# A change to a kernel

A Trainium2 kernel in Tile. Each change is traced through the code before it is run; then its result is given, and at the end why.

## The inputs

From the reference program:

~~~python
D_MODEL = 1024
BATCH = 1
SEQ = 2048
DEPTH = 1
MIX_WIDTH = D_MODEL
DA_HEADS = 4
DA_QK_DIM = 64
DA_V_DIM = 2 * DA_QK_DIM
DA_WIDTH = DA_HEADS * DA_V_DIM
GLA_HEADS = 4
GLA_V_DIM = 64
GLA_K_DIM = GLA_V_DIM // 2
GLA_WIDTH = GLA_HEADS * GLA_V_DIM
GLA_GATE_RANK = 16
GLA_GATE_NORM = 16.0
GLA_CHUNK = 64
POOL_WINDOWS = (2, 4, 8, 16)
POOL_GROUPS = 4
POOL_WIDTH = MIX_WIDTH - DA_WIDTH - GLA_WIDTH
POOL_GROUP_DIM = POOL_WIDTH // POOL_GROUPS
DA_Q_COLS = DA_HEADS * 2 * DA_QK_DIM
DA_K_COLS = DA_HEADS * 2 * DA_QK_DIM
DA_V_COLS = DA_WIDTH
GLA_Q_COLS = GLA_HEADS * GLA_K_DIM
GLA_K_COLS = GLA_HEADS * GLA_K_DIM
GLA_V_COLS = GLA_WIDTH
GLA_R_COLS = GLA_WIDTH
IN_SIZES = (DA_Q_COLS, DA_K_COLS, DA_V_COLS, GLA_Q_COLS, GLA_K_COLS, GLA_V_COLS, GLA_GATE_RANK, GLA_R_COLS, POOL_WIDTH)
IN_TOTAL = sum(IN_SIZES)
FFN_HIDDEN = -(-8 * D_MODEL // (3 * 256)) * 256
REL_BUCKETS = 32
REL_MAX_DIST = 128
Q_BLOCK = 128
EPS = 1e-6
_drawn_inputs = setup_inputs
def setup_inputs(seed: int = 0) -> dict:
    key = jax.random.key(seed)
    ks = jax.random.split(key, 18)
    f32 = jnp.float32
    def nrm(k, shape, scale):
        return jax.random.normal(k, shape, f32) * scale
    def gain(k, shape):
        return 1.0 + 0.1 * jax.random.normal(k, shape, f32)
    return {
        'x': nrm(ks[0], (BATCH, SEQ, D_MODEL), 1.0),
        'attn_norm_g': gain(ks[1], (DEPTH, D_MODEL)),
        'w_in': nrm(ks[2], (DEPTH, D_MODEL, IN_TOTAL), D_MODEL ** -0.5),
        'q_norm_g': gain(ks[3], (DEPTH, DA_QK_DIM)),
        'k_norm_g': gain(ks[4], (DEPTH, DA_QK_DIM)),
        'lambda_vecs': nrm(ks[5], (DEPTH, 4, DA_QK_DIM), 0.1),
        'da_subln_g': gain(ks[6], (DEPTH, DA_V_DIM)),
        'rel_bias': nrm(ks[7], (REL_BUCKETS, DA_HEADS), 0.5),
        'gla_gate_w': nrm(ks[8], (DEPTH, GLA_GATE_RANK, GLA_HEADS * GLA_K_DIM), GLA_GATE_RANK ** -0.5),
        'gla_gate_b': nrm(ks[9], (DEPTH, GLA_HEADS * GLA_K_DIM), 0.1),
        'gla_norm_g': gain(ks[10], (DEPTH, GLA_V_DIM)),
        'pool_w': nrm(ks[11], (DEPTH, POOL_GROUPS, POOL_GROUP_DIM, POOL_GROUP_DIM), POOL_GROUP_DIM ** -0.5),
        'pool_scale': gain(ks[12], (DEPTH, POOL_WIDTH)),
        'w_out': nrm(ks[13], (DEPTH, MIX_WIDTH, D_MODEL), MIX_WIDTH ** -0.5),
        'ffn_norm_g': gain(ks[14], (DEPTH, D_MODEL)),
        'w_gate': nrm(ks[15], (DEPTH, D_MODEL, FFN_HIDDEN), D_MODEL ** -0.5),
        'w_up': nrm(ks[16], (DEPTH, D_MODEL, FFN_HIDDEN), D_MODEL ** -0.5),
        'w_down': nrm(ks[17], (DEPTH, FFN_HIDDEN, D_MODEL), FFN_HIDDEN ** -0.5),
    }
def setup_inputs(seed=0):
    import zlib
    import numpy as np
    out = dict(_drawn_inputs(seed))
    spreads = {}
    factors = {'gla_gate_b': 4.29}
    for name, (base, spread) in spreads.items():
        noise = np.random.default_rng([zlib.crc32(name.encode()), seed]).standard_normal(out[name].shape)
        drawn = base * np.exp(spread * noise) if base else spread * noise
        out[name] = jnp.asarray(drawn.astype(out[name].dtype))
    for name, factor in factors.items():
        out[name] = (out[name] * factor).astype(out[name].dtype)
    return out
~~~

## The kernel

This version passes the check below. Parts that the changes do not touch are left out, as marked.

~~~python
import math
import numpy as np
import concourse.bass as bass
import concourse.bacc as bacc
from concourse import mybir
from concourse.bass_utils import run_bass_kernel_spmd
from concourse.masks import make_identity
from concourse.tile import TileContext
F32 = mybir.dt.float32
R = mybir.dt.float32r
AF = mybir.ActivationFunctionType
ALU = mybir.AluOpType
PSUM = bass.MemoryType.PSUM
DRAM = bass.MemoryType.DRAM
P = 128
S = 2048
D = 1024
KT = D // P
BLK = 512
NB = S // BLK
HALF = 2 * BLK
NF = 2816 // P
EPS = 1e-6
NEG = -1e30
WINS = (2, 4, 8, 16)
GS = 2
def build(nc, tc, A):
    V, G, ACT, PE, DMA = nc.vector, nc.gpsimd, nc.scalar, nc.tensor, nc.sync
    def f(ap):
        return ap.bitcast(F32)
# ... lines 31 to 33 left out
    cp = root.enter_context(tc.tile_pool(name="cp", bufs=1))
    dp = root.enter_context(tc.tile_pool(name="dp", bufs=1, space=DRAM))
    ps = root.enter_context(tc.tile_pool(name="ps", bufs=4, space=PSUM))
    def pA(n="pA"):
        return ps.tile([P, BLK], F32, tag="A", name=n, bufs=4)
    def pB(n="pB"):
        return ps.tile([P, BLK], F32, tag="B", name=n, bufs=3)
    def pC(n="pC"):
        return ps.tile([P, BLK], F32, tag="C", name=n, bufs=1)
    def mm3(out, pairs, start=True, stop=True):
        n = len(pairs)
        for i, (l, r) in enumerate(pairs):
            PE.matmul(out, l, r, start=start and i == 0, stop=stop and i == n - 1)
    tp0 = ExitStack()
    tp = tp0.enter_context(tc.tile_pool(name="tp", bufs=1))
    def const(name, shape, dt=F32, pool=None):
        return (pool or cp).tile(shape, dt, name=name, tag=name)
    ident = const("ident", [P, P])
# ... lines 52 to 57 left out
    bo64 = const("bo64", [P, P], R)
# ... lines 59 to 70 left out
    def load(name, src, shape, pool=None):
        t = const(name, shape, pool=pool)
        DMA.dma_start(t, src)
        return t
    gA = load("gA", A["attn_g"], [P, KT])
    gF = load("gF", A["ffn_g"], [P, KT])
    qg = load("qg", A["qg"], [P, 1])
    kg = load("kg", A["kg"], [P, 1])
    sg = load("sg", A["sg"], [P, 1])
    glag = load("glag", A["glag"], [P, 1])
    psc = load("psc", A["pscale"], [P, 2])
    gb = load("gb", A["gate_b"], [P, 1])
    winv = load("winv", A["winv"], [P, 2])
    rc16 = load("rc16", A["rc16"], [P, 2, 16])
    smask = load("smask", A["smask"], [P, BLK])
    cmask = load("cmask", A["cmask"], [P, BLK])
    gw2 = load("gw2", A["gw2"], [32, P])
# ... lines 88 to 112 left out
    for h in range(4):
        rb = tp.tile([33, P], F32, name="rb", tag="rb", bufs=1)
        V.tensor_copy(rb, relt[:, h:h + 1].to_broadcast([33, P]))
        pt = pB()
        PE.matmul(pt[:, :384], rb, oneh, start=True, stop=True)
        rows = tp.tile([P, 384], F32, name="rows", tag="rows", bufs=1)
        V.tensor_copy(rows, pt[:, :384])
        td = dp.tile([P * 384], F32, name=f"td{h}", tag=f"td{h}")
        DMA.dma_start(td.rearrange("(p c) -> p c", p=P), rows)
        src = td[127:127 + 383 * P].rearrange("(p c) -> p c", c=383)[:, 0:256]
        DMA.dma_start(biasT[:, h, :], src)
    pwH = const("pwH", [P, 2, P], R)
    pwL = const("pwL", [P, 2, P], R)
# ... lines 126 to 131 left out
    V.tensor_tensor(pwL, pw, f(pwH), op=ALU.subtract)
    tp0.close()
    def dt_(name, shape, dt):
        return dp.tile(shape, dt, name=name, tag=name)
    qd = [[dt_(f"qd{h}_{b}", [2, P, BLK], F32) for b in range(NB)] for h in range(4)]
    kd = [[dt_(f"kd{h}_{b}", [2, P, BLK], F32) for b in range(NB)] for h in range(4)]
    vd = [[dt_(f"vd{h}_{b}", [2, P, 4, P], F32) for b in range(NB)] for h in range(4)]
    gd = [[dt_(f"gd{i}_{b}", [P, BLK], F32) for b in range(NB)] for i in range(4)]
    gvd = [dt_(f"gvd{b}", [2, P, 4, 256], F32) for b in range(NB)]
    lrd = [dt_(f"lrd{b}", [32, BLK], F32) for b in range(NB)]
    mixd = [[dt_(f"mix{i}_{b}", [P, BLK], F32) for b in range(NB)] for i in range(8)]
    def rsq(wp, ms, out, n=BLK, nb=1, e=eps):
        ln = wp.tile([P, BLK], F32, name="ln", tag="ln", bufs=nb)
        ACT.activation(ln[:, :n], ms, AF.Ln, bias=e)
        y0 = wp.tile([P, BLK], F32, name="y0", tag="y0", bufs=nb)
        ACT.activation(y0[:, :n], ln[:, :n], AF.Exp, scale=-0.5)
        y2 = wp.tile([P, BLK], F32, name="y2", tag="y2", bufs=nb)
        ACT.activation(y2[:, :n], y0[:, :n], AF.Square)
        V.scalar_tensor_tensor(y2[:, :n], ms, e, y2[:, :n], ALU.add, ALU.mult)
        V.scalar_tensor_tensor(out, y2[:, :n], -3.0, y0[:, :n], ALU.add, ALU.mult)
    def meansq(wp, sq, ones, n=BLK, nb=1, close=True):
        sH = wp.tile([P, BLK], R, name="sH", tag="sH", bufs=nb)
        sL = wp.tile([P, BLK], R, name="sL", tag="sL", bufs=nb)
        ACT.copy(sH[:, :n], sq)
        G.tensor_tensor(sL[:, :n], sq, f(sH[:, :n]), op=ALU.subtract)
        ms = pB("ms")
        mm3(ms[:, :n], [(ones, sH[:, :n]), (ones, sL[:, :n])], stop=close)
        return ms[:, :n]
    p1 = ExitStack()
    wp = p1.enter_context(tc.tile_pool(name="p1w", bufs=2))
    def W(shape, tag, dt=F32, bufs=2):
        return wp.tile(shape, dt, name=tag, tag=tag, bufs=bufs)
    def wload(src, n=P):
        raw = W([P, KT * P // n, n], "wraw", bufs=2)
        DMA.dma_start(raw, src)
        wH = W([P, KT * P // n, n], "wH", R, bufs=3)
        wL = W([P, KT * P // n, n], "wL", R, bufs=3)
        ACT.copy(wH, raw)
        G.tensor_tensor(wL, raw, f(wH), op=ALU.subtract)
        return wH, wL
    halo = wp.tile([P, 2, 16], F32, name="halo", tag="halo", bufs=1)
    V.memset(halo, 0.0)
    def norm_in(b, hH, hL, rb, rn):
        acc = W([P, BLK], "acc", bufs=1)
        for kt in range(KT):
            xt = W([P, BLK], "xt", bufs=3)
            DMA.dma_start(xt, A["xT"][kt, :, b * BLK:(b + 1) * BLK])
            ACT.activation(hH[:, kt, :], xt, AF.Copy, scale=gA[:, kt:kt + 1])
            V.scalar_tensor_tensor(hL[:, kt, :], xt, gA[:, kt:kt + 1], f(hH[:, kt, :]), ALU.mult, ALU.subtract)
            if kt == 0:
                ACT.activation(acc, xt, AF.Square)
            else:
                sq = W([P, BLK], "sqx", bufs=2)
                ACT.activation(sq, xt, AF.Square)
                G.tensor_tensor(acc, acc, sq, op=ALU.add)
        ms = meansq(wp, acc, o1024)
        rsq(wp, ms, rb)
        V.tensor_scalar(rb, rb, -0.5, None, op0=ALU.mult)
        pt = pB("rnT")
        for j in range(4):
            PE.transpose(pt[:, 32 * j:32 * j + 32], rb[0:32, j * P:(j + 1) * P], ident[0:32, 0:32])
        V.tensor_copy(rn, pt[:, :P].rearrange("p (j c) -> p j c", c=32)[:, :, 0])
    def proj(out, wH, wL, hH, hL, kw=slice(0, P)):
        prs = []
        for kt in range(KT):
            prs += [(wH[:, kt, :], hH[:, kt, :]), (wH[:, kt, :], hL[:, kt, :]), (wL[:, kt, :], hH[:, kt, :])]
        mm3(out, prs)
    def in_proj_half(half):
        bl = [2 * half, 2 * half + 1]
        hn, rbs, rns = {}, {}, {}
        for b in bl:
            hH = W([P, KT, BLK], "hH", R)
            hL = W([P, KT, BLK], "hL", R)
            rb = W([P, BLK], "rb")
            rn = W([P, 4], "rn")
            norm_in(b, hH, hL, rb, rn)
            hn[b] = (hH, hL)
            rbs[b], rns[b] = rb, rn
        for c in range(3):
            vw = [wload(A["w_v"][c, q], 256) for q in range(2)]
            for b in bl:
                hH, hL = hn[b]
                oH = W([P, 4, 256], "voH", R, bufs=2)
                oL = W([P, 4, 256], "voL", R, bufs=2)
                for j in range(4):
                    pt = pA()
                    prs = []
                    tk = slice(j * P, (j + 1) * P)
                    for kt in range(KT):
                        vH, vL = vw[kt // 4]
                        k4 = kt % 4
                        prs += [(hH[:, kt, tk], vH[:, k4, :]), (hH[:, kt, tk], vL[:, k4, :]), (hL[:, kt, tk], vH[:, k4, :])]
                    mm3(pt[:, :256], prs)
                    sc = rns[b][:, j:j + 1]
                    ACT.activation(oH[:, j, :], pt[:, :256], AF.Copy, scale=sc)
                    V.scalar_tensor_tensor(oL[:, j, :], pt[:, :256], sc, f(oH[:, j, :]), ALU.mult, ALU.subtract)
                if c < 2:
                    for i in range(2):
                        DMA.dma_start(vd[2 * c + i][b][0], f(oH[:, :, i * P:(i + 1) * P]))
                        DMA.dma_start(vd[2 * c + i][b][1], f(oL[:, :, i * P:(i + 1) * P]))
                else:
                    DMA.dma_start(gvd[b][0], f(oH))
                    DMA.dma_start(gvd[b][1], f(oL))
        for e in range(8):
            wH, wL = wload(A["w_e"][e])
            for b in bl:
                pt = pA()
                proj(pt, wH, wL, *hn[b])
                qs = W([P, BLK], "qs")
                V.tensor_tensor(qs, pt, rbs[b], op=ALU.mult)
                sq = W([P, BLK], "sqq", bufs=1)
                ACT.activation(sq, qs, AF.Square)
                ms = meansq(wp, sq, bo64)
                y = W([P, BLK], "yq", bufs=1)
                rsq(wp, ms, y)
                V.scalar_tensor_tensor(qs, qs, qg if e < 4 else kg, y, ALU.mult, ALU.mult)
                qH = W([P, BLK], "qH", R)
                qL = W([P, BLK], "qL", R)
                ACT.copy(qH, qs)
                G.tensor_tensor(qL, qs, f(qH), op=ALU.subtract)
                dst = (qd if e < 4 else kd)[e % 4][b]
                DMA.dma_start(dst[0], f(qH))
                DMA.dma_start(dst[1], f(qL))
        for i in range(2):
            wH, wL = wload(A["w_e"][12 + i])
            for b in bl:
                pt = pA()
                proj(pt, wH, wL, *hn[b])
                u = W([P, 16 + BLK], "pu", bufs=2)
                V.tensor_copy(u[:, 0:16], halo[:, i, :])
                V.tensor_tensor(u[:, 16:], pt, rbs[b], op=ALU.mult)
                V.tensor_copy(halo[:, i, :], u[:, BLK:BLK + 16])
                n = BLK + 16
                cur, lo, w = u, 0, 1
                sums = {}
                while w < WINS[2 * i + 1]:
                    s = W([P, BLK + 16], "ws%d" % (w if w < 4 else w // 4), bufs=1)
                    lo = lo + w
                    G.tensor_tensor(s[:, lo:], cur[:, lo:], cur[:, lo - w:n - w], op=ALU.add)
                    cur, w = s, 2 * w
                    sums[w] = s
                po = W([P, BLK], "sqq", bufs=1)
                for j in range(2):
                    r = slice(64 * j, 64 * j + 64)
                    s = sums[WINS[2 * i + j]]
                    V.scalar_tensor_tensor(po[r, :], s[r, 16:], winv[r, i:i + 1], u[r, 16:], ALU.mult, ALU.subtract)
                    if b == 0:
                        V.tensor_tensor(po[r, :16], s[r, 16:32], rc16[r, i, :], op=ALU.mult)
                        V.tensor_tensor(po[r, :16], po[r, :16], u[r, 16:32], op=ALU.subtract)
                pH = W([P, BLK], "qH", R)
                pL = W([P, BLK], "qL", R)
                ACT.copy(pH, po)
                G.tensor_tensor(pL, po, f(pH), op=ALU.subtract)
                pt = pB()
                mm3(pt, [(pwH[:, i, :], pH), (pwH[:, i, :], pL), (pwL[:, i, :], pH)])
                co = W([P, BLK], "qs", bufs=2)
                V.tensor_scalar(co, pt, psc[:, i:i + 1], None, op0=ALU.mult)
                DMA.dma_start(mixd[6 + i][b], co)
        for i in range(4):
            wH, wL = wload(A["w_e"][8 + i])
            for b in bl:
                pt = pA()
                proj(pt, wH, wL, *hn[b])
                r = W([P, BLK], "qs")
                V.tensor_tensor(r, pt, rbs[b], op=ALU.mult)
                DMA.dma_start(gd[i][b], r)
        raw = W([P, KT, P], "wraw", bufs=2)
        DMA.dma_start(raw[:, :, :16], A["w_lr"])
        lrw = W([P, KT, P], "wH", R, bufs=3)
        V.memset(f(lrw), 0.0)
        ACT.copy(lrw[:, :, 0:16], raw[:, :, 0:16])
        V.tensor_tensor(lrw[:, :, 16:32], raw[:, :, 0:16], f(lrw[:, :, 0:16]), op=ALU.subtract)
        for b in bl:
            pt = pA()
            prs = []
            for kt in range(KT):
                prs += [(lrw[:, kt, :], hn[b][0][:, kt, :]), (lrw[:, kt, :], hn[b][1][:, kt, :])]
            mm3(pt, prs)
            lr = W([P, BLK], "qs")
            V.tensor_tensor(lr[0:32, :], pt[0:32, :], rbs[b][0:32, :], op=ALU.mult)
            DMA.dma_start(lrd[b], lr[0:32, :])
    def gla(wp):
        def W(shape, tag, dt=F32, bufs=1):
            return wp.tile(shape, dt, name=tag, tag=tag, bufs=bufs)
        def logsig(z, out):
            az = W([P, BLK], "az")
            ACT.activation(az, z, AF.Abs)
            ACT.activation(az, az, AF.Exp, scale=-1.0)
            ACT.activation(az, az, AF.Ln, bias=1.0)
            V.scalar_tensor_tensor(out, z, 0.0, az, ALU.min, ALU.subtract)
# ... lines 322 to 329 left out
        for b in range(NB):
            gl = []
            for i in range(4):
                t = W([P, BLK], "g%d" % i)
                DMA.dma_start(t, gd[i][b])
                gl.append(t)
            gq, gk, r0, r1 = gl
            lr = W([32, BLK], "lr")
            DMA.dma_start(lr, lrd[b])
            gvH = W([P, 4, 256], "gvH", R)
            gvL = W([P, 4, 256], "gvL", R)
            DMA.dma_start(f(gvH), gvd[b][0])
            DMA.dma_start(f(gvL), gvd[b][1])
            pz = pB()
            PE.matmul(pz, gw2, lr, start=True, stop=True)
            z = W([P, BLK], "z")
            V.tensor_scalar(z, pz, gb, None, op0=ALU.add)
            logsig(z, z)
            bc = W([P, BLK], "bc")
            V.tensor_tensor_scan(bc, smask, z, 0.0, op0=ALU.mult, op1=ALU.add)
            eb = W([P, BLK], "eb")
            ACT.activation(eb, bc, AF.Exp, scale=1.0 / 16)
            ki = W([P, BLK], "ki")
            ACT.activation(ki, bc, AF.Exp, scale=-1.0 / 16)
            ke = W([P, BLK], "ke")
            b3 = bc.rearrange("p (c t) -> p c t", t=64)
            V.tensor_tensor(ke.rearrange("p (c t) -> p c t", t=64), b3[:, :, 63:64].to_broadcast([P, 8, 64]), b3, op=ALU.subtract)
            ACT.activation(ke, ke, AF.Exp, scale=1.0 / 16)
# ... lines 358 to 360 left out
            qdH = W([P, BLK], "qdH", R)
            qdL = W([P, BLK], "qdL", R)
            ACT.copy(qdH, gq)
            G.tensor_tensor(qdL, gq, f(qdH), op=ALU.subtract)
            kiH = W([P, BLK], "kiH", R)
            kiL = W([P, BLK], "kiL", R)
            ACT.copy(kiH, ki)
            G.tensor_tensor(kiL, ki, f(kiH), op=ALU.subtract)
            yield
            ob = W([P, 2, BLK], "ob")
            for j in range(4):
# ... lines 372 to 384 left out
                pt = pB()
# ... lines 386 to 388 left out
                V.tensor_tensor(at, pt, cmask, op=ALU.mult)
# ... lines 390 to 393 left out
                po = pC()
# ... lines 395 to 399 left out
                for c in range(2):
                    ch = 2 * j + c
                    tc_ = slice(j * P + c * 64, j * P + c * 64 + 64)
# ... lines 403 to 406 left out
                    for pr in range(2):
                        vs = slice(P * pr, P * pr + P)
                        for d_ in range(2):
                            c0 = 256 * pr + P * d_ + 64 * c
                            last = c == 1 and pr == 1 and d_ == 1
                            mm3(po[:, c0:c0 + 64], [(stH[:, vs], qdH[:, tc_]), (stH[:, vs], qdL[:, tc_]), (stL[:, vs], qdH[:, tc_])],
                                start=False, stop=last)
# ... lines 414 to 418 left out
                po4 = po.rearrange("p (a d t) -> p a d t", a=2, d=2)
# ... lines 420 to 423 left out
            for i, r in ((0, r0), (1, r1)):
                ls = W([P, BLK], "z")
# ... lines 426 to 429 left out
                ACT.activation(sq, ob[:, i, :], AF.Square)
                ms = meansq(wp, sq, bo64)
                y = W([P, BLK], "yq")
                rsq(wp, ms, y)
                V.scalar_tensor_tensor(y, ob[:, i, :], glag, y, ALU.mult, ALU.mult)
                G.tensor_tensor(y, y, r, op=ALU.mult)
                DMA.dma_start(mixd[4 + i][b], y)
            yield
    def attention(ap, half, kb):
        def T(shape, tag, dt=F32, bufs=2):
            return ap.tile(shape, dt, name=tag, tag=tag, bufs=bufs)
        nk = HALF * (half + 1)
        for h in range(4):
            K = T([P, 2, nk], "K", R, bufs=kb)
            VV = T([P, 2, nk // P, P], "VV", R, bufs=kb)
# ... lines 445 to 448 left out
            for qb in (2 * half, 2 * half + 1):
                Q = T([P, 4, BLK], "Q", R, bufs=2)
# ... lines 451 to 514 left out
    def p2_half(wp, half):
        def T(shape, tag, dt=F32, bufs=2):
            return wp.tile(shape, dt, name=tag, tag=tag, bufs=bufs)
        bl = [2 * half, 2 * half + 1]
# ... lines 519 to 527 left out
        def wl(src, t):
            raw = T([P, KT, P], "raw")
            DMA.dma_start(raw, src)
            wH = T([P, KT, P], t + "H", R)
            wL = T([P, KT, P], t + "L", R)
            ACT.copy(wH, raw)
            G.tensor_tensor(wL, raw, f(wH), op=ALU.subtract)
            return wH, wL
# ... lines 536 to 551 left out
        hn = {}
# ... lines 553 to 576 left out
        def down(grp, first, last):
            for d in range(KT):
                for b in bl:
                    pt = pA()
                    prs = []
                    for (fH, fL, dH, dL) in grp:
                        ds = slice(d * P, (d + 1) * P)
                        prs += [(dH[:, ds], fH[b]), (dH[:, ds], fL[b]), (dL[:, ds], fH[b])]
                    mm3(pt, prs)
                    V.tensor_tensor(h2[b][:, d, :], h2[b][:, d, :], pt, op=ALU.add)
                    if last:
                        DMA.dma_start(A["outT"][d, :, b * BLK:(b + 1) * BLK], h2[b][:, d, :])
# ... lines 589 to 619 left out
    in_proj_half(0)
    in_proj_half(1)
    p1.close()
    with tc.tile_pool(name="att", bufs=2) as ap, tc.tile_pool(name="gla", bufs=2) as gp:
        ga, aa = gla(gp), attention(ap, 0, 2)
        for _ in range(8):
            next(aa)
            for _ in range(3):
                next(ga)
    with tc.tile_pool(name="att1", bufs=2) as ap:
        for _ in attention(ap, 1, 2):
            pass
    with tc.tile_pool(name="p2", bufs=2) as w2:
# ... lines 633 to 635 left out
def _bucket_onehot():
    d = 255 - np.arange(384)
    max_exact = 16
    dd = np.maximum(d, 0)
    large = max_exact + (np.log(np.maximum(dd, 1).astype(np.float32) / np.float32(max_exact))
                         / np.float32(math.log(128 / max_exact)) * np.float32(32 - max_exact)).astype(np.int32)
    large = np.minimum(large, 31)
    b = np.where(dd < max_exact, dd, large)
    oh = np.zeros((33, 384), np.float32)
    for j in range(384):
        oh[b[j] if d[j] >= 0 else 32, j] = 1.0
    return oh
def layout(inp):
    i = {k: np.asarray(v) for k, v in inp.items()}
    c = np.ascontiguousarray
    def kt(w):
        return w.reshape(KT, P, -1).transpose(1, 0, 2)
    a = {}
    a["xT"] = c(i["x"][0].T.reshape(KT, P, S))
    a["attn_g"] = c(i["attn_norm_g"][0].reshape(KT, P).T)
    a["ffn_g"] = c(i["ffn_norm_g"][0].reshape(KT, P).T)
    w = i["w_in"][0]
    cols = [0 + P * e for e in range(8)] + [1536, 1664, 2064, 2192, 2320, 2448]
    a["w_e"] = c(np.stack([kt(w[:, s:s + P]) for s in cols]))
    a["w_v"] = c(np.stack([kt(w[:, s:s + 256]).reshape(P, 2, 4, 256).transpose(1, 0, 2, 3) for s in (1024, 1280, 1792)]))
    a["w_lr"] = c(kt(w[:, 2048:2064]))
    a["qg"] = c(np.tile(i["q_norm_g"][0], 2)[:, None])
    a["kg"] = c(np.tile(i["k_norm_g"][0], 2)[:, None])
    a["sg"] = c(i["da_subln_g"][0][:, None])
    a["glag"] = c(np.tile(i["gla_norm_g"][0], 2)[:, None])
    a["pscale"] = c(i["pool_scale"][0].reshape(2, P).T)
    a["gate_b"] = c(i["gla_gate_b"][0][:, None])
    a["gw2"] = c(np.concatenate([i["gla_gate_w"][0]] * 2, 0))
    a["lv"] = c(i["lambda_vecs"][0].reshape(1, 256))
    a["rel"] = c(i["rel_bias"])
    a["pool_w"] = c(i["pool_w"][0])
    a["w_o"] = c(np.stack([kt(i["w_out"][0][:, P * d:P * d + P]) for d in range(KT)]))
    a["w_g"] = c(np.stack([kt(i["w_gate"][0][:, P * d:P * d + P]) for d in range(NF)]))
    a["w_u"] = c(np.stack([kt(i["w_up"][0][:, P * d:P * d + P]) for d in range(NF)]))
    a["w_d"] = c(i["w_down"][0].reshape(NF, P, D))
    a["oneh"] = _bucket_onehot()
    winv = np.zeros((P, 2), np.float32)
    rc = np.zeros((P, 2, 16), np.float32)
    for g, win in enumerate(WINS):
        r = slice(64 * (g % 2), 64 * (g % 2) + 64)
        winv[r, g // 2] = np.float32(1.0 / win)
        rc[r, g // 2] = (1.0 / np.minimum(np.arange(16) + 1, win)).astype(np.float32)
    a["winv"], a["rc16"] = winv, rc
    sm = np.ones((P, BLK), np.float32)
    sm[:, ::64] = 0
    a["smask"] = sm
    k, q = np.arange(P)[:, None], np.arange(P)[None, :]
    a["cmask"] = np.tile(((k // 64 == q // 64) & (k <= q)).astype(np.float32), (1, 4))
    return a
def kernel(**inputs):
    arrays = layout(inputs)
    nc = bacc.Bacc("TRN2", target_bir_lowering=False, num_devices=1)
    aps = {k: nc.dram_tensor(k, v.shape, mybir.dt.from_np(v.dtype), kind="ExternalInput").ap()
           for k, v in arrays.items()}
    aps["outT"] = nc.dram_tensor("outT", (KT, P, S), F32, kind="ExternalOutput").ap()
    with TileContext(nc) as tc:
        build(nc, tc, aps)
    r = run_bass_kernel_spmd(nc, [arrays], core_ids=[0])
    o = np.asarray(r.results[0]["outT"])
    return np.ascontiguousarray(o.reshape(D, S).T)[None]
~~~

## The check

Each version is built for the chip and then run in the instruction-level simulator with its race detector on. The run must end, and the outputs must be finite and agree with the reference within bounds. A version can fail by a data race, a semaphore race, a deadlock, NaN or inf, wrong values, a read of memory that it has not written, or a refusal by the build. The simulator fills memory that was never written with NaN and refuses most reads of bytes that still belong to an earlier tile. Tile gives a tile its slot at its first write; tiles of one tag take their slots in the order in which the code first writes them, while other ready work may be reordered; a deadlock over slots is found when the kernel is built.

## Change 1, to the kernel above

~~~diff
--- before.py
+++ after.py
@@ -82,9 +82,9 @@
     gb = load("gb", A["gate_b"], [P, 1])
     winv = load("winv", A["winv"], [P, 2])
     rc16 = load("rc16", A["rc16"], [P, 2, 16])
-    smask = load("smask", A["smask"], [P, BLK])
-    cmask = load("cmask", A["cmask"], [P, BLK])
-    gw2 = load("gw2", A["gw2"], [32, P])
+    smask = load("smask", A["smask"], [P, 256])
+    cmask = load("cmask", A["cmask"], [P, P])
+    gw = load("gw", A["gw"], [16, P])
     V.tensor_scalar(qg, qg, -0.5 * 0.125, None, op0=ALU.mult)
     V.tensor_scalar(kg, kg, -0.5, None, op0=ALU.mult)
     V.tensor_scalar(sg, sg, -0.5 * 0.8, None, op0=ALU.mult)
@@ -138,20 +138,20 @@
     vd = [[dt_(f"vd{h}_{b}", [2, P, 4, P], F32) for b in range(NB)] for h in range(4)]
     gd = [[dt_(f"gd{i}_{b}", [P, BLK], F32) for b in range(NB)] for i in range(4)]
     gvd = [dt_(f"gvd{b}", [2, P, 4, 256], F32) for b in range(NB)]
-    lrd = [dt_(f"lrd{b}", [32, BLK], F32) for b in range(NB)]
+    lrd = [dt_(f"lrd{b}", [16, BLK], F32) for b in range(NB)]
     mixd = [[dt_(f"mix{i}_{b}", [P, BLK], F32) for b in range(NB)] for i in range(8)]
     def rsq(wp, ms, out, n=BLK, nb=1, e=eps):
-        ln = wp.tile([P, BLK], F32, name="ln", tag="ln", bufs=nb)
+        ln = wp.tile([P, n], F32, name="ln", tag="ln", bufs=nb)
         ACT.activation(ln[:, :n], ms, AF.Ln, bias=e)
-        y0 = wp.tile([P, BLK], F32, name="y0", tag="y0", bufs=nb)
+        y0 = wp.tile([P, n], F32, name="y0", tag="y0", bufs=nb)
         ACT.activation(y0[:, :n], ln[:, :n], AF.Exp, scale=-0.5)
-        y2 = wp.tile([P, BLK], F32, name="y2", tag="y2", bufs=nb)
+        y2 = ln
         ACT.activation(y2[:, :n], y0[:, :n], AF.Square)
         V.scalar_tensor_tensor(y2[:, :n], ms, e, y2[:, :n], ALU.add, ALU.mult)
         V.scalar_tensor_tensor(out, y2[:, :n], -3.0, y0[:, :n], ALU.add, ALU.mult)
     def meansq(wp, sq, ones, n=BLK, nb=1, close=True):
-        sH = wp.tile([P, BLK], R, name="sH", tag="sH", bufs=nb)
-        sL = wp.tile([P, BLK], R, name="sL", tag="sL", bufs=nb)
+        sH = wp.tile([P, n], R, name="sH", tag="sH", bufs=nb)
+        sL = wp.tile([P, n], R, name="sL", tag="sL", bufs=nb)
         ACT.copy(sH[:, :n], sq)
         G.tensor_tensor(sL[:, :n], sq, f(sH[:, :n]), op=ALU.subtract)
         ms = pB("ms")
@@ -162,26 +162,27 @@
     def W(shape, tag, dt=F32, bufs=2):
         return wp.tile(shape, dt, name=tag, tag=tag, bufs=bufs)
     def wload(src, n=P):
-        raw = W([P, KT * P // n, n], "wraw", bufs=2)
+        k = KT if n == P else 4
+        raw = W([P, k, n], "wraw", bufs=2)
         DMA.dma_start(raw, src)
-        wH = W([P, KT * P // n, n], "wH", R, bufs=3)
-        wL = W([P, KT * P // n, n], "wL", R, bufs=3)
+        wH = W([P, k, n], "wH", R, bufs=3)
+        wL = W([P, k, n], "wL", R, bufs=3)
         ACT.copy(wH, raw)
-        G.tensor_tensor(wL, raw, f(wH), op=ALU.subtract)
+        V.tensor_tensor(wL, raw, f(wH), op=ALU.subtract)
         return wH, wL
     halo = wp.tile([P, 2, 16], F32, name="halo", tag="halo", bufs=1)
     V.memset(halo, 0.0)
     def norm_in(b, hH, hL, rb, rn):
         acc = W([P, BLK], "acc", bufs=1)
         for kt in range(KT):
-            xt = W([P, BLK], "xt", bufs=3)
+            xt = W([P, BLK], "xt", bufs=2)
             DMA.dma_start(xt, A["xT"][kt, :, b * BLK:(b + 1) * BLK])
             ACT.activation(hH[:, kt, :], xt, AF.Copy, scale=gA[:, kt:kt + 1])
             V.scalar_tensor_tensor(hL[:, kt, :], xt, gA[:, kt:kt + 1], f(hH[:, kt, :]), ALU.mult, ALU.subtract)
             if kt == 0:
                 ACT.activation(acc, xt, AF.Square)
             else:
-                sq = W([P, BLK], "sqx", bufs=2)
+                sq = W([P, BLK], "sqx", bufs=1)
                 ACT.activation(sq, xt, AF.Square)
                 G.tensor_tensor(acc, acc, sq, op=ALU.add)
         ms = meansq(wp, acc, o1024)
@@ -196,125 +197,153 @@
         for kt in range(KT):
             prs += [(wH[:, kt, :], hH[:, kt, :]), (wH[:, kt, :], hL[:, kt, :]), (wL[:, kt, :], hH[:, kt, :])]
         mm3(out, prs)
-    def in_proj_half(half):
-        bl = [2 * half, 2 * half + 1]
-        hn, rbs, rns = {}, {}, {}
-        for b in bl:
-            hH = W([P, KT, BLK], "hH", R)
-            hL = W([P, KT, BLK], "hL", R)
-            rb = W([P, BLK], "rb")
-            rn = W([P, 4], "rn")
-            norm_in(b, hH, hL, rb, rn)
-            hn[b] = (hH, hL)
-            rbs[b], rns[b] = rb, rn
-        for c in range(3):
-            vw = [wload(A["w_v"][c, q], 256) for q in range(2)]
-            for b in bl:
-                hH, hL = hn[b]
-                oH = W([P, 4, 256], "voH", R, bufs=2)
-                oL = W([P, 4, 256], "voL", R, bufs=2)
-                for j in range(4):
-                    pt = pA()
-                    prs = []
-                    tk = slice(j * P, (j + 1) * P)
-                    for kt in range(KT):
-                        vH, vL = vw[kt // 4]
-                        k4 = kt % 4
-                        prs += [(hH[:, kt, tk], vH[:, k4, :]), (hH[:, kt, tk], vL[:, k4, :]), (hL[:, kt, tk], vH[:, k4, :])]
-                    mm3(pt[:, :256], prs)
-                    sc = rns[b][:, j:j + 1]
-                    ACT.activation(oH[:, j, :], pt[:, :256], AF.Copy, scale=sc)
-                    V.scalar_tensor_tensor(oL[:, j, :], pt[:, :256], sc, f(oH[:, j, :]), ALU.mult, ALU.subtract)
-                if c < 2:
-                    for i in range(2):
-                        DMA.dma_start(vd[2 * c + i][b][0], f(oH[:, :, i * P:(i + 1) * P]))
-                        DMA.dma_start(vd[2 * c + i][b][1], f(oL[:, :, i * P:(i + 1) * P]))
-                else:
-                    DMA.dma_start(gvd[b][0], f(oH))
-                    DMA.dma_start(gvd[b][1], f(oL))
-        for e in range(8):
-            wH, wL = wload(A["w_e"][e])
-            for b in bl:
-                pt = pA()
-                proj(pt, wH, wL, *hn[b])
-                qs = W([P, BLK], "qs")
-                V.tensor_tensor(qs, pt, rbs[b], op=ALU.mult)
-                sq = W([P, BLK], "sqq", bufs=1)
-                ACT.activation(sq, qs, AF.Square)
-                ms = meansq(wp, sq, bo64)
-                y = W([P, BLK], "yq", bufs=1)
-                rsq(wp, ms, y)
-                V.scalar_tensor_tensor(qs, qs, qg if e < 4 else kg, y, ALU.mult, ALU.mult)
-                qH = W([P, BLK], "qH", R)
-                qL = W([P, BLK], "qL", R)
-                ACT.copy(qH, qs)
-                G.tensor_tensor(qL, qs, f(qH), op=ALU.subtract)
-                dst = (qd if e < 4 else kd)[e % 4][b]
-                DMA.dma_start(dst[0], f(qH))
-                DMA.dma_start(dst[1], f(qL))
-        for i in range(2):
-            wH, wL = wload(A["w_e"][12 + i])
-            for b in bl:
-                pt = pA()
-                proj(pt, wH, wL, *hn[b])
-                u = W([P, 16 + BLK], "pu", bufs=2)
-                V.tensor_copy(u[:, 0:16], halo[:, i, :])
-                V.tensor_tensor(u[:, 16:], pt, rbs[b], op=ALU.mult)
-                V.tensor_copy(halo[:, i, :], u[:, BLK:BLK + 16])
-                n = BLK + 16
-                cur, lo, w = u, 0, 1
-                sums = {}
-                while w < WINS[2 * i + 1]:
-                    s = W([P, BLK + 16], "ws%d" % (w if w < 4 else w // 4), bufs=1)
-                    lo = lo + w
-                    G.tensor_tensor(s[:, lo:], cur[:, lo:], cur[:, lo - w:n - w], op=ALU.add)
-                    cur, w = s, 2 * w
-                    sums[w] = s
-                po = W([P, BLK], "sqq", bufs=1)
-                for j in range(2):
-                    r = slice(64 * j, 64 * j + 64)
-                    s = sums[WINS[2 * i + j]]
-                    V.scalar_tensor_tensor(po[r, :], s[r, 16:], winv[r, i:i + 1], u[r, 16:], ALU.mult, ALU.subtract)
-                    if b == 0:
-                        V.tensor_tensor(po[r, :16], s[r, 16:32], rc16[r, i, :], op=ALU.mult)
-                        V.tensor_tensor(po[r, :16], po[r, :16], u[r, 16:32], op=ALU.subtract)
-                pH = W([P, BLK], "qH", R)
-                pL = W([P, BLK], "qL", R)
-                ACT.copy(pH, po)
-                G.tensor_tensor(pL, po, f(pH), op=ALU.subtract)
-                pt = pB()
-                mm3(pt, [(pwH[:, i, :], pH), (pwH[:, i, :], pL), (pwL[:, i, :], pH)])
-                co = W([P, BLK], "qs", bufs=2)
-                V.tensor_scalar(co, pt, psc[:, i:i + 1], None, op0=ALU.mult)
-                DMA.dma_start(mixd[6 + i][b], co)
-        for i in range(4):
-            wH, wL = wload(A["w_e"][8 + i])
-            for b in bl:
-                pt = pA()
-                proj(pt, wH, wL, *hn[b])
-                r = W([P, BLK], "qs")
-                V.tensor_tensor(r, pt, rbs[b], op=ALU.mult)
-                DMA.dma_start(gd[i][b], r)
-        raw = W([P, KT, P], "wraw", bufs=2)
-        DMA.dma_start(raw[:, :, :16], A["w_lr"])
-        lrw = W([P, KT, P], "wH", R, bufs=3)
-        V.memset(f(lrw), 0.0)
-        ACT.copy(lrw[:, :, 0:16], raw[:, :, 0:16])
-        V.tensor_tensor(lrw[:, :, 16:32], raw[:, :, 0:16], f(lrw[:, :, 0:16]), op=ALU.subtract)
-        for b in bl:
+    def unit_weights(u):
+        kind, i = u
+        if kind == "v":
+            n = 272 if i == 2 else 256
+            src = [A["w_gv"][q] for q in range(2)] if i == 2 else [A["w_v"][i, q] for q in range(2)]
+            return [wload(t, n) for t in src]
+        return [wload(A["w_e"][i])]
+    def v_unit(c, vw, b, hn, rn):
+        hH, hL = hn
+        n = 272 if c == 2 else 256
+        if c == 2:
+            lrn = W([P, 4, 16], "lrn", bufs=1)
+        for j in range(4):
+            if j % 2 == 0:
+                oH = W([P, 2, 256], "voH", R, bufs=1)
+                oL = W([P, 2, 256], "voL", R, bufs=1)
             pt = pA()
             prs = []
+            tk = slice(j * P, (j + 1) * P)
             for kt in range(KT):
-                prs += [(lrw[:, kt, :], hn[b][0][:, kt, :]), (lrw[:, kt, :], hn[b][1][:, kt, :])]
-            mm3(pt, prs)
-            lr = W([P, BLK], "qs")
-            V.tensor_tensor(lr[0:32, :], pt[0:32, :], rbs[b][0:32, :], op=ALU.mult)
-            DMA.dma_start(lrd[b], lr[0:32, :])
+                vH, vL = vw[kt // 4]
+                k4 = kt % 4
+                prs += [(hH[:, kt, tk], vH[:, k4, :n]), (hH[:, kt, tk], vL[:, k4, :n]), (hL[:, kt, tk], vH[:, k4, :n])]
+            mm3(pt[:, :n], prs)
+            sc = rn[:, j:j + 1]
+            ACT.activation(oH[:, j % 2, :], pt[:, :256], AF.Copy, scale=sc)
+            V.scalar_tensor_tensor(oL[:, j % 2, :], pt[:, :256], sc, f(oH[:, j % 2, :]), ALU.mult, ALU.subtract)
+            if c == 2:
+                V.tensor_scalar(lrn[:, j, :], pt[:, 256:272], sc, None, op0=ALU.mult)
+            if j % 2:
+                jj = slice(j - 1, j + 1)
+                for s, t in ((0, oH), (1, oL)):
+                    if c < 2:
+                        for i in range(2):
+                            DMA.dma_start(vd[2 * c + i][b][s][:, jj, :], f(t[:, :, i * P:(i + 1) * P]))
+                    else:
+                        DMA.dma_start(gvd[b][s][:, jj, :], f(t))
+        if c == 2:
+            pt = pB()
+            for j in range(4):
+                PE.transpose(pt[0:16, j * P:(j + 1) * P], lrn[:, j, :], ident)
+            lrt = W([16, BLK], "lrt", bufs=1)
+            ACT.copy(lrt, pt[0:16, :])
+            DMA.dma_start(lrd[b], lrt)
+    def e_unit(e, wt, b, hn, rb):
+        pt = pA()
+        proj(pt, wt[0], wt[1], *hn)
+        if e < 8:
+            qs = W([P, BLK], "qs", bufs=2)
+            V.tensor_tensor(qs, pt, rb, op=ALU.mult)
+            sq = W([P, BLK], "sqq", bufs=1)
+            ACT.activation(sq, qs, AF.Square)
+            ms = meansq(wp, sq, bo64)
+            y = W([P, BLK], "yq", bufs=1)
+            rsq(wp, ms, y)
+            V.scalar_tensor_tensor(qs, qs, qg if e < 4 else kg, y, ALU.mult, ALU.mult)
+            qH = W([P, BLK], "qH", R)
+            qL = W([P, BLK], "qL", R)
+            ACT.copy(qH, qs)
+            G.tensor_tensor(qL, qs, f(qH), op=ALU.subtract)
+            dst = (qd if e < 4 else kd)[e % 4][b]
+            DMA.dma_start(dst[0], f(qH))
+            DMA.dma_start(dst[1], f(qL))
+        elif e < 12:
+            r = W([P, BLK], "qs", bufs=2)
+            V.tensor_tensor(r, pt, rb, op=ALU.mult)
+            DMA.dma_start(gd[e - 8][b], r)
+        else:
+            i = e - 12
+            u = W([P, 16 + BLK], "pu", bufs=1)
+            V.tensor_copy(u[:, 0:16], halo[:, i, :])
+            V.tensor_tensor(u[:, 16:], pt, rb, op=ALU.mult)
+            V.tensor_copy(halo[:, i, :], u[:, BLK:BLK + 16])
+            n = BLK + 16
+            cur, lo, w = u, 0, 1
+            sums = {}
+            while w < WINS[2 * i + 1]:
+                s = W([P, BLK + 16], "ws%d" % (w if w < 4 else w // 4), bufs=1)
+                lo = lo + w
+                G.tensor_tensor(s[:, lo:], cur[:, lo:], cur[:, lo - w:n - w], op=ALU.add)
+                cur, w = s, 2 * w
+                sums[w] = s
+            po = W([P, BLK], "sqq", bufs=1)
+            for j in range(2):
+                r = slice(64 * j, 64 * j + 64)
+                s = sums[WINS[2 * i + j]]
+                V.scalar_tensor_tensor(po[r, :], s[r, 16:], winv[r, i:i + 1], u[r, 16:], ALU.mult, ALU.subtract)
+                if b == 0:
+                    V.tensor_tensor(po[r, :16], s[r, 16:32], rc16[r, i, :], op=ALU.mult)
+                    V.tensor_tensor(po[r, :16], po[r, :16], u[r, 16:32], op=ALU.subtract)
+            pH = W([P, BLK], "qH", R)
+            pL = W([P, BLK], "qL", R)
+            ACT.copy(pH, po)
+            G.tensor_tensor(pL, po, f(pH), op=ALU.subtract)
+            pt = pB()
+            mm3(pt, [(pwH[:, i, :], pH), (pwH[:, i, :], pL), (pwL[:, i, :], pH)])
+            co = W([P, BLK], "qs", bufs=2)
+            V.tensor_scalar(co, pt, psc[:, i:i + 1], None, op0=ALU.mult)
+            DMA.dma_start(mixd[6 + i][b], co)
+    UN = [("e", 8), ("e", 9), ("v", 2), ("e", 10), ("e", 11), ("v", 0), ("v", 1)] \
+        + [("e", 4 * (i % 2) + i // 2) for i in range(8)] + [("e", 12), ("e", 13)]
+    def in_proj():
+        seq = []
+        nU = len(UN)
+        for half in range(2):
+            b0, b1 = 2 * half, 2 * half + 1
+            for k in range(nU):
+                if k in (0, nU - 2):
+                    seq += [(half, k, b0), (half, k + 1, b0), (half, k, b1), (half, k + 1, b1)]
+                elif k in (1, nU - 1):
+                    continue
+                else:
+                    seq += [(half, k, b0), (half, k, b1)]
+        hn, wts = {}, {}
+        def need_w(half, k):
+            if half < 2 and (half, k) not in wts:
+                wts[(half, k)] = unit_weights(UN[k])
+        def need_b(b):
+            if b < NB and b not in hn:
+                hH = W([P, KT, BLK], "hH", R)
+                hL = W([P, KT, BLK], "hL", R)
+                rb = W([P, BLK], "rb")
+                rn = W([P, 4], "rn")
+                norm_in(b, hH, hL, rb, rn)
+                hn[b] = (hH, hL, rb, rn)
+        need_w(0, 0)
+        for si, (half, k, b) in enumerate(seq):
+            need_b(b)
+            need_w(half, k)
+            nk = k + 1
+            need_w(half + nk // nU, nk % nU)
+            kind, i = UN[k]
+            hH, hL, rb, rn = hn[b]
+            if kind == "v":
+                v_unit(i, wts[(half, k)], b, (hH, hL), rn)
+            else:
+                e_unit(i, wts[(half, k)][0], b, (hH, hL), rb)
+            if (k, b % 2) == (nU - 1, 0):
+                need_b(b + 2)
+            if (k, b % 2) == (nU - 1, 1):
+                need_b(b + 2)
+            yield half, k, b
     def gla(wp):
         def W(shape, tag, dt=F32, bufs=1):
             return wp.tile(shape, dt, name=tag, tag=tag, bufs=bufs)
         def logsig(z, out):
-            az = W([P, BLK], "az")
+            az = W([P, 256], "az")
             ACT.activation(az, z, AF.Abs)
             ACT.activation(az, az, AF.Exp, scale=-1.0)
             ACT.activation(az, az, AF.Ln, bias=1.0)
@@ -327,48 +356,51 @@
             for k in range(2):
                 G.memset(f(qbd[s][k]), 0.0)
                 G.memset(f(kez[s][k]), 0.0)
-        for b in range(NB):
+        N2 = 256
+        for sb in range(S // N2):
+            b, o = sb // 2, (sb % 2) * N2
             gl = []
             for i in range(4):
-                t = W([P, BLK], "g%d" % i)
-                DMA.dma_start(t, gd[i][b])
+                t = W([P, N2], "g%d" % i)
+                DMA.dma_start(t, gd[i][b][:, o:o + N2])
                 gl.append(t)
             gq, gk, r0, r1 = gl
-            lr = W([32, BLK], "lr")
-            DMA.dma_start(lr, lrd[b])
-            gvH = W([P, 4, 256], "gvH", R)
-            gvL = W([P, 4, 256], "gvL", R)
-            DMA.dma_start(f(gvH), gvd[b][0])
-            DMA.dma_start(f(gvL), gvd[b][1])
+            lr = W([16, N2], "lr")
+            DMA.dma_start(lr, lrd[b][:, o:o + N2])
+            gvH = W([P, 2, 256], "gvH", R)
+            gvL = W([P, 2, 256], "gvL", R)
+            DMA.dma_start(f(gvH), gvd[b][0][:, o // P:o // P + 2, :])
+            DMA.dma_start(f(gvL), gvd[b][1][:, o // P:o // P + 2, :])
             pz = pB()
-            PE.matmul(pz, gw2, lr, start=True, stop=True)
-            z = W([P, BLK], "z")
-            V.tensor_scalar(z, pz, gb, None, op0=ALU.add)
+            PE.matmul(pz[:, :N2], gw, lr, start=True, stop=True)
+            z = W([P, N2], "z")
+            V.tensor_scalar(z, pz[:, :N2], gb, None, op0=ALU.add)
             logsig(z, z)
-            bc = W([P, BLK], "bc")
+            bc = W([P, N2], "bc")
             V.tensor_tensor_scan(bc, smask, z, 0.0, op0=ALU.mult, op1=ALU.add)
-            eb = W([P, BLK], "eb")
+            eb = W([P, N2], "eb")
             ACT.activation(eb, bc, AF.Exp, scale=1.0 / 16)
-            ki = W([P, BLK], "ki")
+            ki = W([P, N2], "ki")
             ACT.activation(ki, bc, AF.Exp, scale=-1.0 / 16)
-            ke = W([P, BLK], "ke")
             b3 = bc.rearrange("p (c t) -> p c t", t=64)
-            V.tensor_tensor(ke.rearrange("p (c t) -> p c t", t=64), b3[:, :, 63:64].to_broadcast([P, 8, 64]), b3, op=ALU.subtract)
-            ACT.activation(ke, ke, AF.Exp, scale=1.0 / 16)
+            V.tensor_tensor(z.rearrange("p (c t) -> p c t", t=64), b3[:, :, 63:64].to_broadcast([P, 4, 64]), b3, op=ALU.subtract)
+            ke = W([P, N2], "ke")
+            ACT.activation(ke, z, AF.Exp, scale=1.0 / 16)
+            yield
             V.scalar_tensor_tensor(gq, gq, 32.0 ** -0.5, eb, ALU.mult, ALU.mult)
             G.tensor_tensor(ki, ki, gk, op=ALU.mult)
             G.tensor_tensor(ke, ke, gk, op=ALU.mult)
-            qdH = W([P, BLK], "qdH", R)
-            qdL = W([P, BLK], "qdL", R)
+            qdH = W([P, N2], "qdH", R)
+            qdL = W([P, N2], "qdL", R)
             ACT.copy(qdH, gq)
             G.tensor_tensor(qdL, gq, f(qdH), op=ALU.subtract)
-            kiH = W([P, BLK], "kiH", R)
-            kiL = W([P, BLK], "kiL", R)
+            kiH = W([P, N2], "kiH", R)
+            kiL = W([P, N2], "kiL", R)
             ACT.copy(kiH, ki)
             G.tensor_tensor(kiL, ki, f(kiH), op=ALU.subtract)
+            ob = W([P, 2, N2], "ob")
             yield
-            ob = W([P, 2, BLK], "ob")
-            for j in range(4):
+            for j in range(2):
                 tk = slice(j * P, (j + 1) * P)
                 qbH, qbL = qbd[0][j % 2], qbd[1][j % 2]
                 kzH, kzL = kez[0][j % 2], kez[1][j % 2]
@@ -382,59 +414,61 @@
                     r = slice(64 * c, 64 * c + 64)
                     ACT.copy(kzH[r, c, :], pt[r, 0:P])
                     V.tensor_tensor(kzL[r, c, :], pt[r, 0:P], f(kzH[r, c, :]), op=ALU.subtract)
+                yield
                 pt = pB()
                 qbH2, qbL2 = qbH.rearrange("p h t -> p (h t)"), qbL.rearrange("p h t -> p (h t)")
                 mm3(pt, [(kiH[:, tk], qbH2), (kiH[:, tk], qbL2), (kiL[:, tk], qbH2)])
                 at = W([P, BLK], "at")
-                V.tensor_tensor(at, pt, cmask, op=ALU.mult)
+                V.tensor_tensor(at.rearrange("p (h t) -> p h t", h=4), pt.rearrange("p (h t) -> p h t", h=4), cmask.rearrange("p (o t) -> p o t", o=1).to_broadcast([P, 4, P]), op=ALU.mult)
                 atH = W([P, BLK], "atH", R)
                 atL = W([P, BLK], "atL", R)
                 ACT.copy(atH, at)
                 G.tensor_tensor(atL, at, f(atH), op=ALU.subtract)
+                yield
                 po = pC()
                 for pr in range(2):
                     cs = slice(256 * pr, 256 * pr + 256)
                     vs = slice(P * pr, P * pr + P)
                     mm3(po[:, cs], [(gvH[:, j, vs], atH[:, cs]), (gvH[:, j, vs], atL[:, cs]), (gvL[:, j, vs], atH[:, cs])],
                         start=pr == 0, stop=False)
+                po4 = po.rearrange("p (a d t) -> p a d t", a=2, d=2)
                 for c in range(2):
                     ch = 2 * j + c
-                    tc_ = slice(j * P + c * 64, j * P + c * 64 + 64)
+                    t0 = j * P + c * 64
                     stH = W([P, 256], "stH", R, bufs=2)
                     stL = W([P, 256], "stL", R, bufs=2)
                     ACT.copy(stH, state)
                     G.tensor_tensor(stL, state, f(stH), op=ALU.subtract)
+                    dup = [t[:, t0:t0 + 64].rearrange("p (o t) -> p o t", o=1).to_broadcast([P, 2, 64]) for t in (qdH, qdL)]
                     for pr in range(2):
                         vs = slice(P * pr, P * pr + P)
-                        for d_ in range(2):
-                            c0 = 256 * pr + P * d_ + 64 * c
-                            last = c == 1 and pr == 1 and d_ == 1
-                            mm3(po[:, c0:c0 + 64], [(stH[:, vs], qdH[:, tc_]), (stH[:, vs], qdL[:, tc_]), (stL[:, vs], qdH[:, tc_])],
-                                start=False, stop=last)
+                        mm3(po4[:, pr, :, 64 * c:64 * c + 64], [(stH[:, vs], dup[0]), (stH[:, vs], dup[1]), (stL[:, vs], dup[0])],
+                            start=False, stop=c == 1 and pr == 1)
                     pu_ = pB()
                     mm3(pu_[:, :256], [(kzH[:, c, :], gvH[:, j, :]), (kzH[:, c, :], gvL[:, j, :]), (kzL[:, c, :], gvH[:, j, :])])
                     for h in range(4):
                         r, cs = slice(32 * h, 32 * h + 32), slice(64 * h, 64 * h + 64)
                         V.scalar_tensor_tensor(state[r, cs], state[r, cs], eb[r, ch * 64 + 63:ch * 64 + 64], pu_[r, cs], ALU.mult, ALU.add)
-                po4 = po.rearrange("p (a d t) -> p a d t", a=2, d=2)
+                    if c == 0:
+                        yield
                 for d_ in range(2):
                     r = slice(64 * d_, 64 * d_ + 64)
                     ACT.copy(ob[r, :, tk], po4[r, :, d_, :])
                 yield
             for i, r in ((0, r0), (1, r1)):
-                ls = W([P, BLK], "z")
+                ls = W([P, N2], "z")
                 logsig(r, ls)
                 ACT.activation(ls, ls, AF.Exp)
                 G.tensor_tensor(r, r, ls, op=ALU.mult)
                 sq = W([P, BLK], "at")
-                ACT.activation(sq, ob[:, i, :], AF.Square)
-                ms = meansq(wp, sq, bo64)
-                y = W([P, BLK], "yq")
-                rsq(wp, ms, y)
+                ACT.activation(sq[:, :N2], ob[:, i, :], AF.Square)
+                ms = meansq(wp, sq[:, :N2], bo64, n=N2)
+                y = W([P, N2], "yq")
+                rsq(wp, ms, y, n=N2)
                 V.scalar_tensor_tensor(y, ob[:, i, :], glag, y, ALU.mult, ALU.mult)
                 G.tensor_tensor(y, y, r, op=ALU.mult)
-                DMA.dma_start(mixd[4 + i][b], y)
-            yield
+                DMA.dma_start(mixd[4 + i][b][:, o:o + N2], y)
+                yield
     def attention(ap, half, kb):
         def T(shape, tag, dt=F32, bufs=2):
             return ap.tile(shape, dt, name=tag, tag=tag, bufs=bufs)
@@ -617,18 +651,25 @@
                 down(pend, False, False)
             pend = grp
         down(pend, False, True)
-    in_proj_half(0)
-    in_proj_half(1)
+    gp_ = tc.tile_pool(name="gla", bufs=1)
+    gp = gp_.__enter__()
+    ga, done, owed = gla(gp), 0, 0.0
+    STEPS = 12
+    for half, k, b in in_proj():
+        if k == 2:
+            owed += 2 * STEPS
+        n = min(owed, 2)
+        for _ in range(int(n)):
+            next(ga, None)
+            owed -= 1
+    for _ in ga:
+        pass
+    gp_.__exit__(None, None, None)
     p1.close()
-    with tc.tile_pool(name="att", bufs=2) as ap, tc.tile_pool(name="gla", bufs=2) as gp:
-        ga, aa = gla(gp), attention(ap, 0, 2)
-        for _ in range(8):
-            next(aa)
-            for _ in range(3):
-                next(ga)
-    with tc.tile_pool(name="att1", bufs=2) as ap:
-        for _ in attention(ap, 1, 2):
-            pass
+    with tc.tile_pool(name="att", bufs=2) as ap:
+        for half in range(2):
+            for _ in attention(ap, half, 2):
+                pass
     with tc.tile_pool(name="p2", bufs=2) as w2:
         p2_half(w2, 0)
         p2_half(w2, 1)
@@ -657,15 +698,15 @@
     w = i["w_in"][0]
     cols = [0 + P * e for e in range(8)] + [1536, 1664, 2064, 2192, 2320, 2448]
     a["w_e"] = c(np.stack([kt(w[:, s:s + P]) for s in cols]))
-    a["w_v"] = c(np.stack([kt(w[:, s:s + 256]).reshape(P, 2, 4, 256).transpose(1, 0, 2, 3) for s in (1024, 1280, 1792)]))
-    a["w_lr"] = c(kt(w[:, 2048:2064]))
+    a["w_v"] = c(np.stack([kt(w[:, s:s + 256]).reshape(P, 2, 4, 256).transpose(1, 0, 2, 3) for s in (1024, 1280)]))
+    a["w_gv"] = c(kt(w[:, 1792:2064]).reshape(P, 2, 4, 272).transpose(1, 0, 2, 3))
     a["qg"] = c(np.tile(i["q_norm_g"][0], 2)[:, None])
     a["kg"] = c(np.tile(i["k_norm_g"][0], 2)[:, None])
     a["sg"] = c(i["da_subln_g"][0][:, None])
     a["glag"] = c(np.tile(i["gla_norm_g"][0], 2)[:, None])
     a["pscale"] = c(i["pool_scale"][0].reshape(2, P).T)
     a["gate_b"] = c(i["gla_gate_b"][0][:, None])
-    a["gw2"] = c(np.concatenate([i["gla_gate_w"][0]] * 2, 0))
+    a["gw"] = c(i["gla_gate_w"][0])
     a["lv"] = c(i["lambda_vecs"][0].reshape(1, 256))
     a["rel"] = c(i["rel_bias"])
     a["pool_w"] = c(i["pool_w"][0])
@@ -681,11 +722,11 @@
         winv[r, g // 2] = np.float32(1.0 / win)
         rc[r, g // 2] = (1.0 / np.minimum(np.arange(16) + 1, win)).astype(np.float32)
     a["winv"], a["rc16"] = winv, rc
-    sm = np.ones((P, BLK), np.float32)
+    sm = np.ones((P, 256), np.float32)
     sm[:, ::64] = 0
     a["smask"] = sm
     k, q = np.arange(P)[:, None], np.arange(P)[None, :]
-    a["cmask"] = np.tile(((k // 64 == q // 64) & (k <= q)).astype(np.float32), (1, 4))
+    a["cmask"] = ((k // 64 == q // 64) & (k <= q)).astype(np.float32)
     return a
 def kernel(**inputs):
     arrays = layout(inputs)
~~~

### Trace

1. The hunks in order.
   - Constants: `smask` becomes [128,256], `cmask` [128,128], and `gw2` [32,128] becomes `gw` [16,128].
   - `lrd` becomes [16,512].
   - `rsq` and `meansq` size tiles by `n`, and `y2` reuses `ln`.
   - `wload` takes width 272 and its subtract moves to `V`. `xt` drops to 2 slots and `sqx` to 1.
   - `in_proj_half` becomes generator `in_proj` with units `UN` and weight prefetch (tags `wraw`, `wH`, `wL`). Low-rank columns ride in `v_unit(2)` through a `pB` transpose.
   - `gla` runs over 256-token sub-blocks, with more yields.
   - The driver interleaves `gla` with `in_proj`, and attention runs alone afterwards.
   - `layout` adds `w_gv` and `gw`, and trims `w_v`.

2. Constants and names. `gw` [16,128] as stationary and `lr` [16,256] as moving contract over 16 and give [128,256], which fits one bank. The old form used 32 rows because the high and low weight parts gave two partial projections. `v_unit` now adds all three products into the same 16 columns, so one copy of the gate weight is right. `w_gv` is columns 1792 to 2064: 256 values, then 16 low-rank ones, reshaped to [2,128,4,272]. `a` supplies both new names, and no printed line still uses `w_lr` or `gw2`.

3. `y2 = ln` in `rsq`: `ln` is read by the Exp into `y0`, then overwritten by Square of `y0`. Square reads `y0`, which depends on that Exp. The later multiply reads `ms`, `e` and `y2`. The value is unchanged.

4. `v_unit` with `c == 2`: `mm3(pt[:, :n])` has 272 fp32, 1088 bytes, inside a 2 KiB bank. `lrn[:, j, :]` is [128,16], and the four transposes fill `pt[0:16, 0:512]`. They are written side by side without accumulation, so bit clearing by one does no harm to another's data. `ACT.copy(lrt, pt[0:16, :])` reads only written columns.

5. Could `wH` with 3 slots deadlock? At (0, k=1, b0), live tiles are e8, e9 and the first half of v2; the second half needs the slot of e8. Its release waits for the unit (0,0,b1), emitted later. Those matmuls need hH and hL of block 1 (second slots), not the v2 tile, so they can become ready and run ahead. At k=5, v0 holds 2 and v1 asks for 2; the fourth waits on v0's matmuls, which likewise need nothing from it. No cycle appears in the printed lines.

6. The `gla` step count. Per sub-block: one yield after `ke`, one after `ob`, four in each of two `j` trips (before `at`, before `po`, at `c == 0`, at the end), and two in the last loop: 1+1+8+2 = 12. That equals `STEPS`. For the unseen setup lines: the old driver called `next(ga)` 24 times, and the old loop gave (1+4+1)·4 = 24, which leaves no spare yield in the setup.

7. PSUM across a yield: `po` in tag C has one slot and stays open over the `c == 0` yield. Only `pC` uses that tag, and `in_proj` draws from A and B. `start=pr == 0` clears the bank once; the second pair then overwrites where bits are clear, and the state products add. The Trainium skill says exactly that about first_mm and clear bits. The strided output [128,2,64] covers the same columns as the old `d_` loop.

8. Who writes what `gla` loads, before the load? The first `next(ga)` runs `for i in range(4)` with `DMA.dma_start(t, gd[i][b][:, o:o + N2])`, then loads `lrd[b]` and `gvd[b]`, all before its first yield. For sb=0, b=0, it reads `gd[0][0]`, `gd[1][0]`, `gd[2][0]`, `gd[3][0]`.
   - Writers: `DMA.dma_start(gd[e - 8][b], r)` in `e_unit`, for e = 8, 9, 10, 11.
   - `UN` puts ("e",8) at k=0, ("e",9) at k=1, ("v",2) at k=2, ("e",10) at k=3, ("e",11) at k=4.

9. Running the driver by hand. `seq` starts (0,0,0), (0,1,0), (0,0,1), (0,1,1), (0,2,0), (0,2,1), (0,3,0), and so on. For the first four yields `owed` is 0.0, so `n` = 0. At (0,2,0), `if k == 2: owed += 2 * STEPS` makes it 24, and `n = min(owed, 2)` is 2. So `next(ga)` is called at once, twice. Written by then: `gd[0]` and `gd[1]` for blocks 0 and 1, and `gvd[0]` and `lrd[0]` from the unit just done. Not written: `gd[2][0]` (at (0,3,0)) and `gd[3][0]` (at (0,4,0)).

10. Does anything postpone those loads? `r0` and `r1` are used only in the final `for i, r` loop, several steps later, but the DMA is issued in the first step, where the code traces it. Tile derives dependencies from the order of the trace: with the read first, `e_unit(10)`'s later write is ordered after it, not before. The loads therefore find DRAM bytes nobody wrote on any schedule. No other printed line writes `gd`.

11. Other trips. sb=1 starts at step 13, six yields after (0,2,0), at (0,5,0); `gd[2][0]` and `gd[3][0]` exist by then. sb=2 starts at step 25, the thirteenth yield, at (0,8,0); block 1 is written. Half 0 has 30 yields from k=2 on, enough for all 48 steps, so sb=4 starts at (1,2,2). There `gd[2][2]` and `gd[3][2]` are again unwritten, so the fault recurs.

12. Pool nesting: `gp_` opens after `p1` and closes before `p1.close()`. The space total cannot be formed, as `gla`'s setup is partly left out. Attention and p2_half are left out too; `mixd[4 + i]` halves [0:256] and [256:512] are both written by the drain loop `for _ in ga`.

13. Weighing. The certain fault is the load of `gd[2][0]` and `gd[3][0]` in the first `gla` step, before units e10 and e11 of block 0. It does not depend on timing. Were the load let through, NaN in `r0` and `r1` would reach `mixd[4]` and `mixd[5]`, but the unwritten read is met first. A refusal at build over a tile read before its first write is a lesser possibility. The forecast is a read of memory never written.

Verdict before the run: it reads memory that it has not written, or goes out of bounds (chance of passing: 3 in 100).

### Result

The version produced NaN or inf.

~~~text
NonfiniteError: gd2_0_244 has 32768 nan elements, 100%
~~~

## Trying a fix

Steps 8 to 10 found this. `gd2_0` is `gd[2][0]`; 32768 is 128 × 256, one `t` load, wholly NaN. The driver's `if k == 2:` calls `gla` before unit k=3 writes it. `gd[3][0]` and, in half 1, block 2 share the slip. Granting steps from k=4 mends all.

~~~diff
--- before.py
+++ after.py
@@ -657,5 +657,5 @@
     STEPS = 12
     for half, k, b in in_proj():
-        if k == 2:
+        if k == 4:
             owed += 2 * STEPS
         n = min(owed, 2)
~~~

At (half,4,b0) all four `gd` tiles, `gvd` and `lrd` of the even block are traced as written. The odd block's first load is step 25, at (half,10,b0), well after its units. From k=4 there are 13 units times 2, 26 yields, for 48 steps at two each, so each half drains before the next. Slot counts stay the same; the shifted interleaving or a numerical fault hidden behind the NaN remains the small risk. Chance of passing: 88 in 100.

The patched version passed the check.

The run confirms that the unwritten load was the one fault that the check met and that the new interleaving builds and gives right values; the patched version was not run on a chip. It cures the fault with one line. What it gives up is the tracing of `gla` steps at the yields of the units k=2 and k=3, four yields in each half.

## Why change 1 failed

A wait that Tile derives can order a load only after a write that is already in the trace. Tile takes dependencies from trace order, so a load traced first gets no edge from its producer, and that later write is placed behind it instead. This follows from the code and from how Tile orders work.

Before the change, both `in_proj_half` calls were traced ahead of `gla`, so the order of units did not matter to it. A chip would be harmed too (not run): the gate rows would hold leftover DRAM bytes, since their values are computed only later.

The trace in hindsight. The cause was reached: steps 8 to 10 found the unwritten `gd` loads, and step 9's hand-run of `owed` decided it. The check reported NaN in the loaded bytes, not a refused read.

One false statement, step 12: both halves of `mixd[4 + i]` "are both written by the drain loop". The sub-blocks need 8·12 = 96 steps. Each half owes 48 and offers 30 yields of up to 2, so the driver's loop runs all 96. The drain only ends the generator and writes nothing; that holds for the patched version too, with 26 yields in each half.

Step 11's repeat at (1,2,2) recounts correctly, though no run shows it alone; the patched version removes it with the same line. The failing version was built and ran as far as the NaN, so step 5's doubt about a slot deadlock, which the build would have found, is settled.

To carry over. When a consumer generator is interleaved with its producer, list every buffer that each of its steps loads and check that each one's writer is traced before the counter releases that step, even if the value is used many steps later.
